# A change to a kernel

A Trainium2 kernel in raw Bass. Each change is traced through the code before it is run; then its result is given, and at the end why.

## The inputs

From the reference program:

~~~python
D_MODEL = 1024
BATCH = 1
SEQ = 256
DEPTH = 2
GRID_W = 64
CTX_LEN = 256
EPS = 1e-6
ROPE_THETA = 10000.0
Q_BLOCK = 128
FOURIER_WIDTH = D_MODEL // 4
FOURIER_GROUPS = 4
FOURIER_GROUP_DIM = FOURIER_WIDTH // FOURIER_GROUPS
DIFF_WIDTH = D_MODEL - FOURIER_WIDTH
DIFF_HEAD_DIM = 64
DIFF_V_DIM = 2 * DIFF_HEAD_DIM
DIFF_HEADS = DIFF_WIDTH // DIFF_V_DIM
IN_WIDTH_EVEN = 3 * DIFF_WIDTH + FOURIER_WIDTH
ATTN_SCALE = DIFF_HEAD_DIM ** -0.5
LAMBDA_STD = 0.1
CONV_WIDTH = 31
D_FF = -(-8 * D_MODEL // (3 * 256)) * 256
N_A_LAYERS = DEPTH // 2
N_B_LAYERS = DEPTH - N_A_LAYERS
D_RNN = D_MODEL
RG_HEADS = 4
RG_BLOCK = D_RNN // RG_HEADS
CONV_W = 4
RG_C = 8.0
HEAD_DIM = 128
N_HEADS = D_MODEL // HEAD_DIM
D_ATT = N_HEADS * HEAD_DIM
MOBA_BLOCK = 256
MOBA_TOPK = 3
Q_CHUNK = 16
NEG_INF = -1e30
_drawn_inputs = setup_inputs
def setup_inputs(seed=0):
    out = dict(first_inputs(seed))
    for name, value in second_inputs(seed + 1).items():
        if name != "x":
            out[name + "_2"] = value
    return out
def setup_inputs(seed=0):
    import zlib
    import numpy as np
    out = dict(_drawn_inputs(seed))
    spreads = {}
    factors = {'ev_lambda_q2': 8.0,
     'od_pw1_b': 8.0,
     'od_dw_b': 6.042,
     'od_ln_g': 3.55,
     'od_ln_b': 7.726,
     'od_pw2_b': 5.187,
     'norm_g_2': 5.685,
     'rg_conv_b_2': 7.574,
     'rg_b_a_2': 8.0,
     'rg_b_x_2': 8.0,
     'kv_norm_g_2': 8.0,
     'kv_mod_b_2': 8.0,
     'final_norm_g_2': 2.795}
    for name, (base, spread) in spreads.items():
        noise = np.random.default_rng([zlib.crc32(name.encode()), seed]).standard_normal(out[name].shape)
        drawn = base * np.exp(spread * noise) if base else spread * noise
        out[name] = jnp.asarray(drawn.astype(out[name].dtype))
    for name, factor in factors.items():
        out[name] = (out[name] * factor).astype(out[name].dtype)
    return out
~~~

## The kernel

This version passes the check below. Parts that the changes do not touch are left out, as marked.

~~~python
from contextlib import ExitStack
import concourse.bass as bass
from concourse import mybir
F32 = mybir.dt.float32
R32 = mybir.dt.float32r
BF16 = mybir.dt.bfloat16
ALU = mybir.AluOpType
ACT = mybir.ActivationFunctionType
AX_X = mybir.AxisListType.X
P = 128
D = 1024
KT = D // P
S = 256
# ... lines 14 to 20 left out
CONV = 31
WAVE = 272
RG_CONV = 4
# ... lines 24 to 30 left out
FCH = D_FF // 256
# ... lines 32 to 37 stand in the diff
_n = 0
# ... lines 39 to 56 left out
WHOLE = {"ss": NT, "ms": 1, "rstd": 1, "xn": NT, "tr": 2 * KT, "full": KT, "hi": KT, "lo": KT}
SPLIT = {"full": KT, "hi": KT, "lo": KT}
# ... lines 59 to 70 stand in the diff
_seen = {}
# ... lines 72 to 85 left out
def at(base, i=None, step=0):
    return base if i is None else i * step + base
def build(nc, t_in, out):
    with ExitStack() as ctx:
        sems = {}
        def sem(name):
            if name not in sems:
                sems[name] = ctx.enter_context(nc.semaphore(name))
            return sems[name]
        def seen(kind, stage, n):
            return sem(kind), STEPS_BEFORE[kind, stage] + n
        ARENA = 16512
        def place(name, shape, offset, dtype=F32):
            return nc.alloc_sbuf_tensor_at(name, shape, dtype, offset=ARENA + offset)
        KB = 1024
# ... lines 101 to 105 left out
        BIG = 116 * KB
# ... lines 107 to 109 left out
        S1 = 188 * KB
        xn = place("xn", [P, NT, D], S1)
        xfull = place("xfull", [P, KT, S], BIG + 40 * KB)
        gate = place("gate", [P, D], 196 * KB)
        SMALL = [200 * KB]
# ... lines 115 to 122 left out
        ident = small("ident", [P, P])
        ones = small("ones", [P, P])
# ... lines 125 to 128 left out
        FOUR_G = SMALL[0]
        four_g = small("four_g", [P, 2, 2, P])
        tap_waves = place("tap_waves", [P, 320], FOUR_G)
        few_waves = place("few_waves", [P, NT, 64], FOUR_G + 1280)
        job_rows = small("job_rows", [P, 256])
# ... lines 134 to 136 left out
        b_col = small("b_col", [P, KT])
# ... lines 138 to 140 left out
        neg_half = small("neg_half", [P, 12])
        lam_tmp = small("lam_tmp", [P, 8])
        mx = small("mx", [P, 2, 2])
        nb = small("nb", [P, 2, 2])
# ... lines 145 to 150 stand in the diff
        ada_rows = place("ada_rows", [P, 2, 512], BIG + 8 * KB)
        silu_pad = place("silu_pad", [P, KT, 32], BIG + 12 * KB)
        ada_sel = place("ada_sel", [P, 4], BIG + 13 * KB)
        ctx_junk = place("ctx_junk", [P, NT, D], BIG + 18 * KB)
        lam_in = place("lam_in", [P, 4, 64], BIG + 16 * KB)
# ... lines 156 to 173 left out
        four_c = place("four_c", [P, 2, P], BIG + 26 * KB)
        four_w = place("four_w", [P, 2, P], BIG + 27 * KB)
# ... lines 176 to 183 left out
        waves = place("waves", [P, NT, 256], BIG + 10 * KB)
        back = place("back", [P, 3, S], BIG + 12 * KB)
# ... lines 186 to 188 left out
        taps = place("taps", [P, D], BIG + 27 * KB)
# ... lines 190 to 198 left out
        bias_gate = place("bias_gate", [P, D], BIG + 34 * KB)
        RUP = S + RG_CONV - 1
# ... lines 201 to 217 left out
        kv_full = place("kv_full", [P, KT, S], BIG + 40 * KB)
# ... lines 219 to 224 stand in the diff
        a_landed = [sem(f"a_landed{i}") for i in range(N_ALAND)]
        s_hi, s_lo, s_used = sem("w_hi"), sem("w_lo"), sem("w_used")
        s_step, s_sums, s_rows = sem("job_step"), sem("job_sums"), sem("job_rows")
        s_red, s_cols = sem("job_turned"), sem("job_cols")
        def kview(w, n=None):
            return w.rearrange("(k p) n -> p k n", p=P)
        def pc(name, k=0, n=1):
            return pcol[:, COL[name] + k:COL[name] + k + n]
        def mc(v, k=0, n=KT):
            return mcol[:, v * KT + k:v * KT + k + n]
        block = ctx.enter_context(nc.Block())
        @block.sync
        def _(sp):
# ... lines 238 to 315 left out
                sp.dma_start(out[0, t * P:(t + 1) * P, :], xn[:, t, :]).then_inc(sem("stored"), 16)
# ... lines 317 to 327 stand in the diff
            def pow_tiles(stage):
                for t in range(NT):
                    pool.wait_ge(*seen("ms", stage, t + 1))
                    pool.tensor_tensor(rstd[:, t:t + 1], ms[:, t:t + 1], neg_half[:, t:t + 1], ALU.pow).then_inc(sem("rstd"), 1)
            def load_job(q, w, col, units=range(4), i=None):
                for j in units:
                    a = 4 * q + j
                    if a >= N_ALAND:
# ... lines 336 to 341 stand in the diff
            pow_half("n_ctx", NT)
            for q in range(3):
                load_job(q, ada[0], (q + 2) * D, range(2))
                if q == 2:
                    pool.wait_ge(sem("rot"), 16)
                    pool.dma_start(dft[:, :, :], t_in["k_dft"].rearrange("(t p) n -> p t n", p=P)).then_inc(sem("dft_in"), 16)
                load_job(q, ada[0], (q + 2) * D, range(2, 4))
# ... lines 349 to 387 stand in the diff
            load_job(12, mod[0], 2 * D, range(2, 4))
# ... lines 389 to 397 stand in the diff
                pool.dma_start(rg_w[n][:, :, :, :], t_in[name][0].rearrange("h (k p) j -> p h k j", p=P)).then_inc(sem(f"rg_w{n}"), 16)
# ... lines 399 to 405 left out
            load_job(16, mod[1], D, range(2))
# ... lines 407 to 412 stand in the diff
            def split_hi(u, i=None):
# ... lines 414 to 416 left out
                act.wait_ge(landed[n % N_LAND], at(32 * (n // N_LAND + 1), i, 32))
                if u >= N_SPLIT:
                    act.wait_ge(s_used, at(u - N_SPLIT + 1, i, 6))
# ... lines 420 to 427 stand in the diff
                    act.activation(junk[:, t, :], src[:, t, :], ACT.Square,
                                   accum_out=ss[:, t:t + 1]).then_inc(sem("ss"), 1)
            def half_squares(stage, residual_steps, ns=range(2 * NT), tiles_first=False):
                for n in ns:
                    t, c = (n // 2, n % 2) if tiles_first else (n % 2, n // 2)
                    act.wait_ge(sem("xres"), residual_steps + n + 1)
# ... lines 434 to 450 left out
            def gate_copy(stage, dst=None, b=4):
                dst = gate if dst is None else dst
                act.wait_ge(*seen("gmm", stage, 1))
                for h in range(2):
                    act.activation(dst[:, 512 * h:512 * h + 512], bank[b + h][:, :], ACT.Copy).then_inc(sem("gate"), 1)
# ... lines 456 to 464 left out
            def load_rows(g):
                r = 0
                for name, n in ROW_GROUPS[g]:
                    if name in ("mod_b_2_0", "mod_b_2_1"):
                        layer = int(name[-1])
# ... lines 470 to 475 left out
            act.dma_start(ident[:, :], t_in["k_ident"]).then_inc(sem("ident_in"), 16)
            load_rows(1)
# ... lines 478 to 497 stand in the diff
            act.activation(ada_rows[:, 1, :], bank[1][:, :], ACT.Copy).then_inc(sem("ada0_rows"), 1)
# ... lines 499 to 505 left out
                act.wait_ge(sem("turn"), n + 1)
# ... lines 507 to 517 left out
            for c in range(5):
# ... lines 519 to 536 left out
                if c >= 1:
# ... lines 538 to 543 stand in the diff
                        act.activation(k_ctx[:, t, :], bank[2 + t][:, :], ACT.Copy).then_inc(sem("in_act"), 1)
                if c == 3:
                    act.wait_ge(s_used, 8)
                    act.wait_ge(sem("turn"), 8)
                    for t in range(NT):
                        act.activation(k_ctx[:, t, 0:256], bank[2 + t][:, 0:256], ACT.Copy).then_inc(sem("in_act"), 1)
# ... lines 550 to 589 left out
            for f in range(2):
                act.wait_ge(sem("four_ft"), f + 1)
                act.activation(ftT[:, f, :], bank[f][:, :], ACT.Copy).then_inc(sem("four_fts"), 1)
            full_hi("sub", o_full, xT_hi, range(HEADS))
            act.wait_ge(sem("four_y"), 1)
            for f in range(2):
                act.activation(xT_hi[:, HEADS + f, :], bank[6][:, 256 * f:256 * f + 256], ACT.Copy).then_inc(sem("four_hi"), 1)
# ... lines 597 to 605 stand in the diff
# ... lines 606 to 610 left out
            def ffn(layer, loops, first_job):
# ... lines 612 to 625 left out
                done = 0
                for q, n in loops:
                    with act.Fori(0, n) as i:
                        for b in range(2):
# ... lines 630 to 634 left out
                            if b == 1:
                                job_copy(q, i)
                            split_hi(u + 4, i)
# ... lines 638 to 644 stand in the diff
                    gate_copy("final", bias_gate, 0)
                half_squares(after, steps, (2, 3)[:1 + layer], tiles_first=True)
            ffn(0, [(4, 5)], 4)
            def spectrum_out(c):
                act.wait_ge(sem("spec_mm"), c + 1)
                dst = spec[:, c, :] if c < 4 else few_spec[:, :]
# ... lines 651 to 657 left out
            tile_hi("n_pw1", xfull, xT_hi, BASE["pw1"] + 2, 4)
# ... lines 659 to 792 left out
            def gate_rows(c):
                act.wait_ge(s_used, base + 2 * c + 2)
                for t in range(NT):
                    act.activation(ag[:, t, 512 * (c - 2):512 * (c - 2) + 512], bank[t][:, :], ACT.Copy).then_inc(sem("att_in_rows"), 1)
# ... lines 797 to 827 left out
        def _(dve):
            count = [0]
            def link(ins):
                count[0] += 1
                ins.then_inc(sem("dve_chain"), 1)
                dve.wait_ge(sem("dve_chain"), count[0])
# ... lines 834 to 840 left out
            def job_units(q, units, i=None):
                c = 0 if JOBS[q] < V_MOD0 else 2
                for j in units:
                    dve.wait_ge(a_landed[j % 2], at(16 * (2 * q + j // 2 + 1), i, 32))
                    for e in range(2):
                        n = 2 * j + e
                        w = a_land[j % 2][:, e * D:e * D + D]
                        if n == 0:
                            if q >= 1:
                                dve.wait_ge(s_sums, at(q, i, 1))
                            ins = dve.tensor_scalar(job_sum[:, :], w, silu_c[:, c, n:n + 1], None, ALU.mult)
                        else:
                            dve.wait_ge(s_step, at(8 * q + n, i, 8))
                            ins = dve.scalar_tensor_tensor(out=job_sum[:, :], in0=w, scalar=silu_c[:, c, n:n + 1],
                                                           in1=job_sum[:, :], op0=ALU.mult, op1=ALU.add)
# ... lines 856 to 862 stand in the diff
                    dst = mcol[:, bass.ds(i * KT + v * KT, KT)]
                    bias = pcol[:, bass.ds(i * KT + (v * KT + (32 if v >= V_MOD0 else 0)), KT)]
                if q < 3:
                    dve.tensor_tensor(dst, COLS[:, 0:KT], bias, ALU.add).then_inc(s_cols, 1)
                    return
                turned = COLS[:, 0:256].rearrange("p (b g r) -> p g b r", b=2, g=4)[:, :, :, 0]
                dve.tensor_tensor(dst.rearrange("p (g b) -> p g b", g=4), turned, bias.rearrange("p (g b) -> p g b", g=4),
                                  ALU.add).then_inc(s_cols, 1)
# ... lines 871 to 894 left out
                    ins.then_inc(sem("full"), 1)
# ... lines 896 to 898 left out
            def gate_diag(stage, col, dst=None):
                g = (gate if dst is None else dst)[:, :].rearrange("p (k f) -> p k f", k=KT)
                dve.tensor_tensor(g, ident[:, :].unsqueeze(1).broadcast_to([P, KT, P]),
                                  col.unsqueeze(2).broadcast_to([P, KT, P]), ALU.mult).then_inc(sem("diag"), 1)
# ... lines 903 to 909 left out
                dve.tensor_tensor(x[:, t, cols], x[:, t, cols], part, ALU.add).then_inc(sem("xres"), 1)
# ... lines 911 to 942 left out
                                      a_col[:, k:k + 1], mc(shift, k, 1), ALU.mult, ALU.add).then_inc(sem("full"), 1)
# ... lines 944 to 969 left out
            full_lo("n_x", xfull, xT_hi, xT_lo, bank[4:8], lambda k: a_col[:, k:k + 1], lambda k: mc(0, k, 1))
# ... lines 971 to 977 stand in the diff
                dve.wait_ge(sem("cols_in"), 3)
                lam = pc("rg_lambda_2", 0, KT)
                link(dve.tensor_scalar(sp_c[:, 2, :], lam, -1.0, 0.0, ALU.mult, ALU.max))
                dve.scalar_tensor_tensor(out=sp_c[:, 0, :], in0=sp_c[:, 2, :], scalar=2.0, in1=lam,
                                         op0=ALU.mult, op1=ALU.add).then_inc(sem("sp_abs"), 1)
# ... lines 983 to 1029 left out
                    dve.wait_ge(sem("turn"), free)
# ... lines 1031 to 1053 left out
            job_units(0, (2,))
# ... lines 1055 to 1061 stand in the diff
            for n, (h, t) in enumerate(ITS):
# ... lines 1063 to 1094 left out
            for f in range(2):
# ... lines 1096 to 1104 stand in the diff
                if stage == "out":
# ... lines 1106 to 1112 stand in the diff
                residual(0, 1, 1, (s_used, BASE[stage] + 2))
# ... lines 1114 to 1123 left out
            def ffn(layer, loops, first_job, left):
# ... lines 1125 to 1136 left out
                if layer == 0:
                    job_units(3, (3,))
# ... lines 1139 to 1147 stand in the diff
                done = 0
                for q, n in loops:
                    with dve.Fori(0, n) as i:
                        for b in range(2):
# ... lines 1152 to 1161 left out
                            else:
# ... lines 1163 to 1165 left out
                                job_cols(q, i)
                                job_units(q + 1, (1,), i)
# ... lines 1168 to 1174 stand in the diff
                residual(*steps[1])
                tile_mean(("n_pw1", "n_final")[layer], 0, 2)
                if layer == 0:
                    tile_normed("n_pw1", 0)
                residual(*steps[2])
                return [steps[3]]
# ... lines 1181 to 1187 stand in the diff
                    dve.wait_ge(sem("pw1_u"), 2 * c)
                for t in range(NT):
                    dve.tensor_tensor(ag_tok[:, t, :], bank[2 * (c % 2) + t][:, :], pw1_bias[:, c, :], ALU.add).then_inc(sem("pw1_ag"), 1)
# ... lines 1191 to 1193 left out
                                      ALU.mult).then_inc(sem("pw1_u"), 1)
# ... lines 1195 to 1199 left out
                    dve.wait_ge(sem("conv_z"), 2 * c)
# ... lines 1201 to 1206 left out
                dve.tensor_tensor(z_re[:, cols], prod[:, 0:256], prod[:, 256:512], ALU.subtract).then_inc(sem("conv_z"), 1)
                dve.wait_ge(sem("conv_prod"), 3 * c + 3)
                dve.tensor_tensor(z_im[:, cols], cross[:, 0:256], cross[:, 256:512], ALU.add).then_inc(sem("conv_z"), 1)
            def few_times_taps(n, rows, after):
                dve.wait_ge(sem("few_mm"), n + 1)
                dve.wait_ge(sem("conv_z"), after)
# ... lines 1213 to 1253 left out
            for k in range(KT):
# ... lines 1255 to 1265 stand in the diff
            dve.wait_ge(*seen("gate", "final", 2))
# ... lines 1267 to 1269 left out
                    tile_mean("n_final", 1, 4)
                tile_normed("n_final", t)
# ... lines 1272 to 1327 left out
            for k in range(KT):
                dve.wait_ge(sem("rg_h"), k + 1)
                dve.wait_ge(*((sem("rg_g"), k // 2 + 1) if k < 4 else (sem("rg_turned"), 7 + (k - 4) // 2)))
                dve.tensor_tensor(y_full[:, k, :], uc[:, k, :], gT[:, k, :], ALU.mult).then_inc(sem("full"), 1)
                if k >= 1:
# ... lines 1333 to 1346 stand in the diff
                            lambda k: mc(V_MOD1, k, 1))
# ... lines 1348 to 1365 left out
            def a_out(n):
                h, t = A_ITS[n]
                b = n % 2
                dve.wait_ge(sem("a_pv"), n + 1)
# ... lines 1370 to 1376 stand in the diff
                    a_max(n + 1)
# ... lines 1378 to 1392 left out
            for k in range(KT):
# ... lines 1394 to 1400 stand in the diff
            tile_mean("n_last", 1, 4)
            dve.wait_ge(*seen("gate", "last", 2))
# ... lines 1403 to 1408 left out
        def _(pe):
# ... lines 1410 to 1428 left out
                        ins.then_inc(sem("part"), 1)
# ... lines 1430 to 1452 left out
            def gate_mm(stage, src=None, b=4):
                src = gate if src is None else src
                pe.wait_ge(*seen("diag", stage, 1))
                for h in range(2):
                    ins = pe.matmul(bank[b + h][:, :], ones[:, :], src[:, 512 * h:512 * h + 512], start=True, stop=True)
# ... lines 1458 to 1493 stand in the diff
                pe.transpose(dst[:, 0:n], prow[0:n, g, :], ident[0:n, 0:n]).then_inc(sem("prow_tr"), 1)
# ... lines 1495 to 1499 left out
            pe.wait_ge(sem("silu_pad"), 1)
# ... lines 1501 to 1534 left out
                        ins.then_inc(sem("turn"), 1)
# ... lines 1536 to 1539 left out
            for c in range(4):
                for side, (event, b) in enumerate(events[c]):
# ... lines 1542 to 1554 left out
                    if c == 1:
# ... lines 1556 to 1566 stand in the diff
                            ins = pe.matmul(bank[2][:, 256 * m + P * f:256 * m + P * f + P], four_c[:, m, :], four_w[:, f, :],
# ... lines 1568 to 1604 left out
            def late_value_products(src, j, ts=range(NT)):
                u = 8 + j
                unit_wait(u)
# ... lines 1608 to 1614 stand in the diff
# ... lines 1615 to 1619 left out
            for n in range(len(ITS)):
                if n + 2 < len(ITS):
# ... lines 1622 to 1628 stand in the diff
# ... lines 1629 to 1641 left out
                ins.then_inc(sem("four_ft"), 1)
# ... lines 1643 to 1655 left out
            def dense(stage, n_chunks, ready=None, after=None, before=None, parts=True, job=(), turn_banks=None,
                      norm_after=None, mid=None, within=None):
                for c in range(n_chunks):
# ... lines 1659 to 1676 left out
                    else:
                        for j in range(2):
                            unit_wait(u + j)
                            half(u + j, j, xT_hi, xT_lo, banks, s_used, ready if c == 0 else None,
                                 part=parts and n_chunks == 2)
                            if (c, j) == (0, 0) and mid is not None:
                                mid()
                            if within is not None:
# ... lines 1685 to 1691 stand in the diff
            dense("out", 2, "sub", mid=gate_mid("out"), norm_after="n_ffn0")
            def ffn(layer, loops, first_job):
# ... lines 1694 to 1712 left out
                            ins.then_inc(sem("part"), 1)
# ... lines 1714 to 1723 left out
# ... lines 1724 to 1730 stand in the diff
                done = 0
                for q, n in loops:
                    with pe.Fori(0, n) as i:
                        for b in range(2):
# ... lines 1735 to 1741 left out
                            if b == 1:
# ... lines 1743 to 1752 stand in the diff
# ... lines 1753 to 1762 left out
# ... lines 1763 to 1771 stand in the diff
# ... lines 1772 to 1781 left out
# ... lines 1782 to 1788 stand in the diff
# ... lines 1789 to 1801 left out
                pe.wait_ge(sem("conv_z"), 2 * c + 2)
# ... lines 1803 to 1843 left out
                    pe.wait_ge(sem("conv_z"), 6)
# ... lines 1845 to 1872 left out
            for c in range(4):
                if c == 0:
                    first_chunk("n_rg", BASE["rg_in"], AFTER_FFN)
                for j in range(2 if c else 0):
# ... lines 1877 to 1883 left out
                    if (c, j) == (1, 1):
                        job_sums(15)
# ... lines 1886 to 1892 stand in the diff
# ... lines 1893 to 1967 left out
# ... lines 1968 to 1974 stand in the diff
# ... lines 1975 to 1988 left out
def constants():
    import numpy as np
    ident = np.eye(P, dtype=np.float32)
    grid_w = 64
    inv = np.float32(10000.0) ** (-np.arange(0, 32, 2, dtype=np.float32) / np.float32(32))
    row = np.repeat(np.arange(S // grid_w, dtype=np.float32), grid_w)
# ... lines 1995 to 2014 left out
        rows = np.zeros((first.shape[0], 32))
        rows[:, 0:few.size], rows[:, 16:16 + few.size] = first, second
        return rows
    waves = np.concatenate([np.cos(angle(many, tok)), -np.sin(angle(many, tok))], axis=1).astype(np.float32)
    cos_f, sin_f = np.cos(angle(few, tok)), np.sin(angle(few, tok))
    few_waves = np.concatenate([packed(cos_f, -sin_f), packed(sin_f, cos_f)], axis=1).astype(np.float32)
    cos_t, sin_t = np.cos(angle(few, tap)), np.sin(angle(few, tap))
    tap_waves = np.concatenate([np.cos(angle(many, tap)), np.sin(angle(many, tap)), packed(cos_t, cos_t), packed(sin_t, sin_t)],
                               axis=1).astype(np.float32)
    times = np.where((np.arange(WAVE // 2 + 1) % (WAVE // 2)) == 0, 1.0, 2.0) / WAVE
    back = np.stack([(np.cos(angle(many, tok)) * times[many]).T, (-np.sin(angle(many, tok)) * times[many]).T,
                     np.tile(packed(cos_f * times[few], -sin_f * times[few]).T, (4, 1))]).astype(np.float32)
# ... lines 2027 to 2040 left out
~~~

## The check

Each version is built for the chip and then run in the instruction-level simulator with its race detector on. The run must end, and the outputs must be finite and agree with the reference within bounds. A version can fail by a data race, a semaphore race, a deadlock, NaN or inf, wrong values, a read of memory that it has not written, or a refusal by the build. The simulator fills memory that was never written with NaN and refuses most reads of bytes that still belong to an earlier tile. The race detector takes semaphore waits and drains, with what follows from them, as order. Queue order serves between TensorE's matmuls and transposes, except in the row-tile case below; on another engine it does not order a compute instruction's write after an earlier compute instruction's read, whatever the distance. It also counts as data races, when nothing orders them, two engines on one PSUM bank and 32-partition quadrant, reads included; two matmuls from different row tiles of one tiling mode into one bank and quadrant; and two Pool instructions in which different Q7 cores both read or both write the same 16 partitions, the cores being counted from each operand's start partition. A wait on an engine's compute instruction covers its earlier compute instructions. Most reads of SBUF or PSUM bytes last written under another tensor's name are refused, padding included.

## Change 1, to the kernel above

~~~diff
--- before.py
+++ after.py
@@ -32,6 +32,18 @@
 NEG = -1e30
 V_MOD0, V_KV, V_MOD1 = 12, 15, 17
 JOBS = list(range(2, 20))
+GATES = {0: "out", 3: "ffn0", 6: "pw2", 9: "ffn1", 12: "rg_out", 17: "att_out"}
+ROW_ONLY = (0, 3, 9, 17)
+SPREADS = ["out", "ffn0", "pw2", "pw2b", "ffn1", "rg_out", "att_out"]
+BIASES_IN = {0: 1, 3: 3, 6: 3, 9: 7, 12: 7, 17: 7}
+def gate_landed(name):
+    return 16 * SPREADS.index(name) + 16
+def rows_upto(q):
+    return sum(p not in (1, 2) for p in range(q + 1))
+def cols_upto(q):
+    return sum(p not in ROW_ONLY for p in range(q + 1))
+def turned_upto(q):
+    return sum(p not in ROW_ONLY and p > 2 for p in range(q + 1))
 STAGES = [("in", 10), ("out", 4), ("ffn0", 3 * FCH), ("pw1", 8), ("pw2", 4), ("ffn1", 3 * FCH),
           ("rg_in", 8), ("rg_out", 4), ("kv", 8), ("att_in", 8), ("att_out", 4)]
 BASE = {}
@@ -59,12 +71,12 @@
 TILED = {"ss": 2 * NT, "ms": NT, "rstd": NT, "xn": NT, "tr": NT * KT, "full": NT * KT, "hi": NT * KT, "lo": NT * KT}
 RESCALED = {"ss": 2 * NT, "ms": NT, "rstd": NT, "xn": NT}
 GATED = {"diag": 1, "gmm": 1, "gate": 2}
-PRODUCT = {**GATED, "part": 2}
+PRODUCT = {"part": 2}
 STEPS = [("n_x", WHOLE), ("n_ctx", WHOLE),
          ("sub", {"ss": 12, "ms": 1, "rstd": 1, "xn": NT, "tr": 2 * HEADS, "full": HEADS, "hi": HEADS, "lo": HEADS}),
-         ("out", PRODUCT), ("n_ffn0", TILED), ("ffn0", {**GATED, "part": 3}), ("n_pw1", TILED),
+         ("out", PRODUCT), ("n_ffn0", TILED), ("ffn0", {"part": 3}), ("n_pw1", TILED),
          ("ln", {"ms": 1, "rstd": 1, **SPLIT}), ("pw2", PRODUCT),
-         ("pw2b", GATED), ("n_ffn1", TILED), ("ffn1", {**GATED, "part": 3}), ("n_final", RESCALED), ("final", GATED),
+         ("n_ffn1", TILED), ("ffn1", {"part": 3}), ("n_final", RESCALED), ("final", GATED),
          ("n_rg", {**TILED, "ss": NT}), ("rg", SPLIT), ("rg_out", PRODUCT), ("n_kv", TILED), ("n_att", {"tr": 2 * KT, **SPLIT}),
          ("ao", {"tr": 2 * KT, "hi": KT, "lo": KT}), ("att_out", PRODUCT), ("n_last", RESCALED), ("last", GATED)]
 STEPS_BEFORE = {}
@@ -145,6 +157,11 @@
         esum = small("esum", [P, 2, 2])
         rsum = small("rsum", [P, 2, 2])
         sp_c = small("sp_c", [P, 8, KT])
+        kept_rows = place("kept_rows", [P, 5 * 256], BIG + 17 * KB)
+        row_bias = {0: place("row_bias0", [P, 256], S1 + 7 * KB), 3: place("row_bias3", [P, 256], BIG + 22 * KB),
+                    6: place("row_bias6", [P, 256], BIG + 23 * KB), 9: place("row_bias9", [P, 256], BIG + 22 * KB),
+                    12: place("row_bias12", [P, 256], BIG + 23 * KB), 17: place("row_bias17", [P, 256], FOUR_G + 1024)}
+        pw2b_rows = place("pw2b_rows", [P, 256], BIG + 17 * KB)
         prow = place("prow", [P, 3, P], 112 * KB)
         ctx_x = place("ctx_x", [P, NT, D], BIG)
         ctx_full = place("ctx_full", [P, KT, S], BIG)
@@ -219,6 +236,8 @@
         last_gate = place("last_gate", [P, D], BIG)
         tmp = place("tmp", [P, 2, 512], BIG + 9 * KB)
         sq_half = place("sq_half", [P, 2, 512], BIG + 13 * KB)
+        gate_dram = {name: nc.dram_tensor(f"gate_{name}", (1, D), F32, kind="Internal").ap()
+                     for name in (*GATES.values(), "pw2b")}
         bank = [ctx.enter_context(nc.psum_tensor(f"bank{i}", [P, 512], F32)) for i in range(8)]
         COLS = bank[7]
         landed = [sem(f"w_landed{i}") for i in range(N_LAND)]
@@ -317,11 +336,11 @@
             sp.wait_ge(sem("stored"), 16 * NT)
         @block.gpsimd
         def _(pool):
-            pool.memset(silu_pad[:, :, :], 0.0).then_inc(sem("silu_zero"), 1)
-            pool.memset(ones[:, :], 1.0).then_inc(sem("ones"), 1)
-            pool.memset(neg_half[:, :], -0.5).then_inc(sem("ones"), 1)
-            pool.memset(four_w[:, :, :], 0.0).then_inc(sem("four_zero"), 1)
-            pool.wait_ge(sem("ones"), 2)
+            pool.memset(silu_pad[:, :, :], 0.0).then_inc(sem("filled"), 1)
+            pool.memset(ones[:, :], 1.0).then_inc(sem("filled"), 1)
+            pool.memset(neg_half[:, :], -0.5).then_inc(sem("filled"), 1)
+            pool.memset(four_w[:, :, :], 0.0).then_inc(sem("filled"), 1)
+            pool.wait_ge(sem("filled"), 3)
             def pow_half(stage, n):
                 pool.wait_ge(*seen("ms", stage, 1))
                 pool.tensor_tensor(rstd[:, 0:n], ms[:, 0:n], neg_half[:, 0:n], ALU.pow).then_inc(sem("rstd"), 1)
@@ -336,6 +355,30 @@
                         pool.wait_ge(s_step, at(2 * (a - N_ALAND) + 2, i, 8))
                     pool.dma_start(a_land[j % 2][:, :].rearrange("p (k n) -> p k n", k=2),
                                    kview(w)[:, 2 * j:2 * j + 2, bass.ds(col, D)]).then_inc(a_landed[j % 2], 16)
+            def load_bias(q, src):
+                for g in range(4):
+                    pool.dma_start(row_bias[q][32 * g:32 * g + 32, :],
+                                   src[:, 256 * g:256 * g + 256].broadcast_to([32, 256])).then_inc(sem("row_bias_in"), 16)
+            def gate_rows(q):
+                pool.wait_ge(sem("row_bias_in"), 64 * BIASES_IN[q])
+                if q in (6, 12):
+                    pool.wait_ge(sem("rows_kept"), 5 * (q // 6))
+                    pool.wait_ge(s_cols, cols_upto(q + 2))
+                    src = kept_rows[:, 512:768]
+                else:
+                    pool.wait_ge(s_rows, rows_upto(q))
+                    src = job_rows[:, :]
+                pool.tensor_tensor(job_rows[:, :], src, row_bias[q][:, :], ALU.add).then_inc(sem("gate_rows"), 1)
+            def spread(rows, dst, name):
+                row = gate_dram[name]
+                for g in range(4):
+                    pool.dma_start(row[0:1, 256 * g:256 * g + 256], rows[32 * g:32 * g + 1, :]).then_inc(sem("gate_out"), 16)
+                pool.wait_ge(sem("gate_out"), 4 * gate_landed(name))
+                pool.dma_start(dst[:, :], row[0:1, :].broadcast_to([P, D])).then_inc(sem("gate_in"), 16)
+            def load_gate(q):
+                pool.wait_ge(sem("gate_rows"), SPREADS.index(GATES[q]) + 1)
+                spread(job_rows, gate, GATES[q])
+            ada_b, mod_b = t_in["ada_b"], t_in["mod_b_2"]
             ada = [t_in["ada_w"][n] for n in range(2)]
             mod = [t_in["mod_w_2"][n] for n in range(2)]
             pow_half("n_x", NT)
@@ -349,39 +392,68 @@
             load_job(3, ada[0], 5 * D, range(2))
             pool.wait_ge(sem("rot"), 16)
             pool.dma_start(mask[:, :], t_in["k_mask"]).then_inc(sem("mask_in"), 16)
+            pool.wait_ge(sem("turn"), 12)
+            load_bias(0, ada_b[0:1, 2 * D:3 * D])
+            gate_rows(0)
             pow_half("sub", 12)
+            pool.wait_ge(sem("four_ft"), 2)
+            load_gate(0)
             load_job(3, ada[0], 5 * D, range(2, 4))
             def zero_ffn():
                 pool.memset(zeros[:, :], 0.0).then_inc(sem("zeros"), 1)
             pow_tiles("n_ffn0")
             load_job(4, ada[1], 0, range(2))
             zero_ffn()
+            load_bias(3, ada_b[0:1, 5 * D:6 * D])
+            load_bias(6, ada_b[1:2, 2 * D:3 * D])
             pool.wait_ge(*seen("lo", "sub", HEADS))
             pool.wait_ge(sem("four_y"), 1)
-            pool.dma_start(taps[0:CONV, :], t_in["od_dw_w"][0]).then_inc(sem("taps_in"), 16)
-            pool.dma_start(tap_waves[0:CONV, :], t_in["k_tap_waves"]).then_inc(sem("taps_in"), 16)
-            pool.dma_start(few_waves[:, :, :], t_in["k_few_waves"].rearrange("(t p) n -> p t n", p=P)).then_inc(sem("taps_in"), 16)
+            pool.dma_start(taps[0:CONV, :], t_in["od_dw_w"][0]).then_inc(sem("conv_in"), 16)
+            pool.dma_start(tap_waves[0:CONV, :], t_in["k_tap_waves"]).then_inc(sem("conv_in"), 16)
+            pool.dma_start(few_waves[:, :, :], t_in["k_few_waves"].rearrange("(t p) n -> p t n", p=P)).then_inc(sem("conv_in"), 16)
             for h in range(2):
                 for c in range(4):
                     pool.dma_start(pw1_bias[:, c, 256 * h:256 * h + 256],
-                                   t_in["od_pw1_b"][0:1, D * h + 256 * c:D * h + 256 * c + 256].broadcast_to([P, 256])).then_inc(sem("pw1_bias_in"), 16)
+                                   t_in["od_pw1_b"][0:1, D * h + 256 * c:D * h + 256 * c + 256].broadcast_to([P, 256])).then_inc(sem("conv_in"), 16)
+            gate_rows(3)
+            pool.wait_ge(sem("xres"), 4)
+            load_gate(3)
             with pool.Fori(0, 5) as i:
                 load_job(4, ada[1], i * D, range(2, 4), i)
                 load_job(5, ada[1], i * D + D, range(2), i)
+            gate_rows(6)
             load_job(9, ada[1], 5 * D, range(2, 4))
             pow_tiles("n_pw1")
             pool.wait_ge(sem("xres"), 8)
             pool.wait_ge(*seen("ss", "n_pw1", 2 * NT))
-            pool.dma_start(waves[:, :, :], t_in["k_waves"].rearrange("(t p) n -> p t n", p=P)).then_inc(sem("waves_in"), 16)
-            pool.dma_start(back[:, :, :], t_in["k_back"].rearrange("c p n -> p c n")).then_inc(sem("waves_in"), 16)
+            pool.dma_start(waves[:, :, :], t_in["k_waves"].rearrange("(t p) n -> p t n", p=P)).then_inc(sem("conv_in"), 16)
+            pool.dma_start(back[:, :, :], t_in["k_back"].rearrange("c p n -> p c n")).then_inc(sem("conv_in"), 16)
+            pool.wait_ge(sem("pw1_u"), 8)
+            load_gate(6)
+            pool.wait_ge(sem("conv_z"), 8)
+            for g in range(4):
+                pool.dma_start(pw2b_rows[32 * g:32 * g + 32, :],
+                               t_in["od_pw2_b"][0:1, 256 * g:256 * g + 256].broadcast_to([32, 256])).then_inc(sem("row_bias_in"), 16)
             pow_half("ln", NT)
-            pool.wait_ge(*seen("gate", "pw2b", 2))
+            pool.wait_ge(sem("row_bias_in"), 64 * 4)
+            pool.tensor_tensor(pw2b_rows[:, :], pw2b_rows[:, :], job_rows[:, :], ALU.mult).then_inc(sem("gate_rows"), 1)
+            pool.wait_ge(*seen("full", "ln", KT))
+            pool.wait_ge(sem("gate_rows"), 4)
+            pool.wait_ge(sem("gate_in"), gate_landed("pw2"))
+            spread(pw2b_rows, bias_gate, "pw2b")
+            load_bias(9, ada_b[1:2, 5 * D:6 * D])
+            load_bias(12, mod_b[0:1, 2 * D:3 * D])
+            load_bias(17, mod_b[1:2, 2 * D:3 * D])
+            pool.wait_ge(sem("gate_in"), gate_landed("pw2b"))
             for n in range(2 * NT):
                 t, cols = n // 2, slice(512 * (n % 2), 512 * (n % 2) + 512)
                 pool.tensor_tensor(x[:, t, cols], x[:, t, cols], bias_gate[:, cols], ALU.add).then_inc(sem("x_bias"), 1)
             load_job(10, mod[0], 0, range(2))
             pow_tiles("n_ffn1")
             zero_ffn()
+            gate_rows(9)
+            pool.wait_ge(sem("xres"), 12)
+            load_gate(9)
             with pool.Fori(0, 2) as i:
                 load_job(10, mod[0], i * D, range(2, 4), i)
                 load_job(11, mod[0], i * D + D, range(2), i)
@@ -389,9 +461,11 @@
             for q in (13, 14):
                 load_job(q, t_in["kv_mod_w_2"], (q - 13) * D)
             load_job(15, mod[1], 0)
+            gate_rows(12)
             pow_tiles("n_final")
             pow_tiles("n_rg")
             pool.wait_ge(sem("xres"), 16)
+            load_gate(12)
             pool.memset(ru_pad[:, :, 0:RG_CONV - 1], 0.0).then_inc(sem("ru_zero"), 1)
             for n, name in enumerate(("rg_w_a_2", "rg_w_x_2")):
                 pool.wait_ge(s_step, 8 * 16 - 2 + 2 * n)
@@ -407,6 +481,9 @@
             pow_tiles("n_kv")
             load_job(16, mod[1], D, range(2, 4))
             load_job(17, mod[1], 2 * D)
+            gate_rows(17)
+            pool.wait_ge(sem("xres"), 20)
+            load_gate(17)
             pow_tiles("n_last")
         @block.scalar
         def _(act):
@@ -420,8 +497,14 @@
                 act.activation(w_hi[u % N_SPLIT][:, :], w_land[n % N_LAND][:, :], ACT.Copy).then_inc(s_hi, 1)
             def job_copy(q, i=None):
                 act.wait_ge(s_sums, at(q + 1, i, 1))
-                if q > 3:
-                    act.wait_ge(s_red, at(q - 3, i, 1))
+                if q >= 4:
+                    act.wait_ge(s_cols, at(cols_upto(q - 1), i, 1))
+                    done = GATES[max(p for p in GATES if p < q and (i is None or p != q))]
+                    act.wait_ge(sem("gate_in"), gate_landed(done))
+                elif q == 3:
+                    act.wait_ge(sem("gate_in"), gate_landed("out"))
+                if i is not None:
+                    act.activation(kept_rows[:, bass.ds(i * 256, 256)], COLS[:, 256:512], ACT.Copy).then_inc(sem("rows_kept"), 1)
                 act.activation(job_rows[:, :], COLS[:, 256:512], ACT.Copy).then_inc(s_rows, 1)
             def norm_square(stage, src, junk):
                 for t in range(NT):
@@ -478,20 +561,20 @@
             act.wait_ge(sem("cols_in"), 1)
             act.activation(silu_c[:, :, :], pcol[:, COL["c"]:COL["c"] + 24].rearrange("p (c k) -> p c k", c=3),
                            ACT.Silu).then_inc(sem("silu_c"), 1)
-            act.wait_ge(sem("silu_zero"), 1)
+            act.wait_ge(sem("filled"), 1)
             act.activation(silu_pad[:, :, 0:2], pcol[:, COL["c"]:COL["c"] + 16].rearrange("p (c k) -> p k c", c=2),
                            ACT.Silu).then_inc(sem("silu_pad"), 1)
             load_rows(2)
             act.dma_start(rope[:, :, :, :], t_in["k_rope"].rearrange("(t p) c d -> p t c d", p=P)).then_inc(sem("rope_in"), 16)
             act.wait_ge(sem("x_in"), 16)
             norm_square("n_x", x, xn)
-            act.dma_start(four_c[:, :, :], t_in["k_dft64"].rearrange("c p n -> p c n")).then_inc(sem("four_in"), 16)
-            act.wait_ge(sem("four_zero"), 1)
+            act.dma_start(four_c[:, :, :], t_in["k_dft64"].rearrange("c p n -> p c n")).then_inc(sem("consts_in"), 16)
+            act.wait_ge(sem("filled"), 4)
             for g in range(4):
                 r = 64 * (g % 2)
-                act.dma_start(four_w[r:r + 64, g // 2, r:r + 64], t_in["ev_fourier_w"][0, g]).then_inc(sem("four_in"), 16)
+                act.dma_start(four_w[r:r + 64, g // 2, r:r + 64], t_in["ev_fourier_w"][0, g]).then_inc(sem("consts_in"), 16)
             for n, name in enumerate(("ev_lambda_q1", "ev_lambda_k1", "ev_lambda_q2", "ev_lambda_k2")):
-                act.dma_start(lam_in[:, n, :], t_in[name][0:1, :].broadcast_to([P, 64])).then_inc(sem("lam_in"), 16)
+                act.dma_start(lam_in[:, n, :], t_in[name][0:1, :].broadcast_to([P, 64])).then_inc(sem("consts_in"), 16)
             act.wait_ge(sem("ada0_used"), ADA0 // 2)
             act.activation(ada_rows[:, 0, :], bank[0][:, :], ACT.Copy).then_inc(sem("ada0_rows"), 1)
             act.wait_ge(sem("ada0_used"), ADA0)
@@ -538,6 +621,8 @@
                     turns(c - 1)
                 if c in (2, 3):
                     split_hi(2 * c + 3)
+                if c == 3:
+                    job_copy(0)
                 if c == 2:
                     act.wait_ge(s_used, 6)
                     for t in range(NT):
@@ -597,9 +682,6 @@
             def dense_out(stage, after, residual_steps):
                 split_hi(BASE[stage] + 2)
                 split_hi(BASE[stage] + 3)
-                gate_copy(stage)
-                if stage == "pw2":
-                    gate_copy("pw2b", bias_gate, 6)
                 if stage == "att_out":
                     gate_copy("last", last_gate, 6)
                 split_hi(BASE[stage] + 4)
@@ -638,7 +720,6 @@
                             hidden_hi(c, i)
                     done += n
                 split_hi(base + 3 * FCH + 1)
-                gate_copy(f"ffn{layer}", b=0)
                 after, steps = ("n_pw1", "n_final")[layer], 4 + 8 * layer
                 half_squares(after, steps, (0, 1), tiles_first=True)
                 if layer == 1:
@@ -856,7 +937,7 @@
                         ins.then_inc(s_step, 1)
             def job_cols(q, i=None):
                 v = JOBS[q]
-                dve.wait_ge(*((s_sums, q + 1) if q < 3 else (s_red, at(q - 2, i, 1))))
+                dve.wait_ge(*((s_sums, q + 1) if q < 3 else (s_red, at(turned_upto(q), i, 1))))
                 if i is None:
                     dst, bias = mcol[:, v * KT:v * KT + KT], pcol[:, v * KT + (32 if v >= V_MOD0 else 0):][:, 0:KT]
                 else:
@@ -971,7 +1052,7 @@
             split_lo(1)
             def lambda_dots():
                 rows_turned(2, bank[3])
-                dve.wait_ge(sem("lam_in"), 64)
+                dve.wait_ge(sem("consts_in"), 144)
                 for n in range(2):
                     dve.tensor_tensor_reduce(lam_junk[:, n, :], lam_in[:, 2 * n, :], lam_in[:, 2 * n + 1, :], 1.0, 0.0,
                                              ALU.mult, ALU.add, lam_tmp[:, n:n + 1]).then_inc(sem("lam_dot"), 1)
@@ -1055,7 +1136,6 @@
             split_lo(8)
             job_units(0, (3,))
             take(3)
-            job_cols(0)
             split_lo(9)
             softplus_lambda()
             row_max(0)
@@ -1096,9 +1176,7 @@
                 dve.tensor_tensor(xT_lo[:, HEADS + f, :], bank[6][:, 256 * f:256 * f + 256],
                                   xT_hi[:, HEADS + f, :].bitcast(F32), ALU.subtract).then_inc(sem("four_lo"), 1)
             job_cols(2)
-            dve.wait_ge(s_cols, 3)
-            dve.wait_ge(sem("four_ft"), 2)
-            gate_diag("out", mc(2))
+            dve.wait_ge(s_cols, cols_upto(2))
             def dense_residual(stage, after):
                 split_lo(BASE[stage] + 2)
                 split_lo(BASE[stage] + 3)
@@ -1106,7 +1184,7 @@
                     job_units(3, (0, 1))
                 if stage == "pw2":
                     job_units(9, (2, 3))
-                dve.wait_ge(*seen("gate", stage, 2))
+                dve.wait_ge(sem("gate_in"), gate_landed(stage))
                 if stage == "pw2":
                     dve.wait_ge(sem("x_bias"), 2 * NT)
                 residual(0, 0, 0, seen("part", stage, 1))
@@ -1139,9 +1217,6 @@
                 hidden(0)
                 split_lo(base + 3)
                 hidden_lo(0)
-                job_cols(first_job - 1)
-                dve.wait_ge(s_cols, first_job)
-                gate_diag(f"ffn{layer}", mc(6 * layer + 5))
                 if layer == 1:
                     gate_diag("final", pc("final_g", 0, KT), bias_gate)
                 job_units(first_job, range(2))
@@ -1168,7 +1243,7 @@
                     done += n
                 split_lo(base + 3 * FCH + 1)
                 name = f"ffn{layer}"
-                dve.wait_ge(*seen("gate", name, 2))
+                dve.wait_ge(sem("gate_in"), gate_landed(name))
                 steps = [(c, t, 2 + 2 * c + t, seen("part", name, 2 * t + c + 1) if (t, c) != (1, 1) else (s_used, base + 3 * FCH))
                          for t in range(NT) for c in range(2)]
                 residual(*steps[0])
@@ -1181,7 +1256,7 @@
             left = ffn(0, [(4, 5)], 4, left)
             mod_cols(pc("mix_norm_g", KT, KT), 7)
             tile_operand("n_pw1", xfull, xT_hi, xT_lo, 6, AFTER_FFN, left, BASE["pw1"] + 2)
-            dve.wait_ge(sem("pw1_bias_in"), 16 * 8)
+            dve.wait_ge(sem("conv_in"), 176)
             def glu(c):
                 dve.wait_ge(s_used, BASE["pw1"] + 2 * c + 2)
                 if c >= 1:
@@ -1255,11 +1330,6 @@
                 dve.wait_ge(*seen("hi", "ln", k + 1))
                 dve.tensor_tensor(xT_lo[:, k, :], xfull[:, k, :], xT_hi[:, k, :].bitcast(F32),
                                   ALU.subtract).then_inc(sem("lo"), 1)
-            gate_diag("pw2", mc(8))
-            link(dve.tensor_tensor(b_col[:, :], mc(8), pc("od_pw2_b", 0, KT), ALU.mult))
-            bg = bias_gate[:, :].rearrange("p (k f) -> p k f", k=KT)
-            dve.tensor_tensor(bg, ident[:, :].unsqueeze(1).broadcast_to([P, KT, P]),
-                              b_col[:, :].unsqueeze(2).broadcast_to([P, KT, P]), ALU.mult).then_inc(sem("diag"), 1)
             mod_cols(pc("ffn_norm_g", KT, KT), 10)
             left = dense_residual("pw2", "n_ffn1")
             left = ffn(1, [(10, 5)], 10, left)
@@ -1333,14 +1403,13 @@
                     rg_low(k - 1)
             rg_low(KT - 1)
             split_lo(base + 9)
-            gate_diag("rg_out", mc(V_MOD0 + 2))
             mod_cols(pc("kv_norm_g_2", 0, KT), V_KV + 1)
             left = dense_residual("rg_out", "n_kv")
             tile_operand("n_kv", kv_full, xT_hi, xT_lo, V_KV, AFTER_DENSE, left, BASE["kv"] + 2)
             for stage in ("kv", "att_in"):
                 if stage == "att_in":
                     job_cols(16)
-                    dve.wait_ge(s_cols, 17)
+                    dve.wait_ge(s_cols, cols_upto(16))
                     mod_cols(pc("norm_g_2", KT, KT), V_MOD1 + 1)
                     dve.wait_ge(s_used, BASE["att_in"])
                     full_lo("n_att", kv_full, xT_hi, xT_lo, bank[2:6], lambda k: a_col[:, k:k + 1],
@@ -1370,7 +1439,6 @@
                 dve.tensor_scalar(ao[:, t, h * P:h * P + P], bank[6 + b][:, 0:P], rsum[:, b, 0:1], None,
                                   ALU.mult).then_inc(sem("a_o"), 1)
             split_lo(BASE["att_in"] + 6)
-            job_cols(17)
             a_max(0)
             for n in range(len(A_ITS)):
                 if n + 1 < len(A_ITS):
@@ -1394,7 +1462,6 @@
                 dve.wait_ge(*seen("hi", "ao", k + 1))
                 dve.tensor_tensor(xT_lo[:, k, :], bank[4 + k // 2][:, 256 * (k % 2):256 * (k % 2) + 256],
                                   xT_hi[:, k, :].bitcast(F32), ALU.subtract).then_inc(sem("lo"), 1)
-            gate_diag("att_out", mc(V_MOD1 + 2))
             gate_diag("last", pc("final_norm_g_2", 0, KT), last_gate)
             left = dense_residual("att_out", "n_last")
             residual(*left[0])
@@ -1458,36 +1525,33 @@
                 ins.then_inc(sem("gmm"), 1)
             def gate_mid(stage):
                 def mid():
-                    gate_mm(stage)
                     if stage == "out":
                         pe.wait_ge(sem("four_lo"), 2)
-                    if stage == "pw2":
-                        gate_mm("pw2b", bias_gate, 6)
                     if stage == "att_out":
                         gate_mm("last", last_gate, 6)
                 return mid
             def job_reduce(q):
                 pe.wait_ge(s_step, 8 * q + 8)
-                if q >= 1:
-                    pe.wait_ge(s_cols, q)
+                pe.wait_ge(*((s_rows, 1) if q == 1 else (s_cols, cols_upto(q - 1))))
                 for k in range(KT):
                     ins = pe.matmul(COLS[:, k:k + 1], job_sum[:, k * P:k * P + P], ones[:, 0:1], start=True, stop=True)
                 ins.then_inc(s_sums, 1)
             def job_sums(q, i=None):
                 pe.wait_ge(s_step, at(8 * q + 8, i, 8))
                 if q >= 1:
-                    pe.wait_ge(s_cols, at(q, i, 1))
+                    pe.wait_ge(s_cols, at(cols_upto(q - 1), i, 1))
+                    pe.wait_ge(s_rows, at(rows_upto(q - 1), i, 1))
                 for g in range(4):
                     ins = pe.matmul(COLS[32 * g:32 * g + 32, 256:512], ones[:, 0:32], job_sum[:, 256 * g:256 * g + 256],
                                     start=True, stop=True)
                 ins.then_inc(s_sums, 1)
             def job_turn(q, i=None):
-                pe.wait_ge(s_rows, at(q - 2, i, 1))
+                pe.wait_ge(s_rows, at(rows_upto(q), i, 1))
                 for b in range(2):
                     ins = pe.transpose(COLS[:, P * b:P * b + P], job_rows[:, P * b:P * b + P], ident[:, :])
                 ins.then_inc(s_red, 1)
             pe.wait_ge(sem("ident_in"), 16)
-            pe.wait_ge(sem("ones"), 2)
+            pe.wait_ge(sem("filled"), 3)
             def turn_rows(g, dst):
                 pe.wait_ge(sem(f"prow{g}"), 16 * len(ROW_GROUPS[g]))
                 n = sum(k for _, k in ROW_GROUPS[g])
@@ -1556,11 +1620,11 @@
                         pe.wait_ge(*seen("full", "n_ctx", KT))
                     if c >= 1 and side == 0:
                         turn_heads(c - 1)
-                    if c >= 3 and side == 0:
-                        job_reduce(c - 3)
+                    if c == 3 and side == 0:
+                        job_sums(0)
                 if c == 0:
                     turn_rows(2, bank[3])
-                    pe.wait_ge(sem("four_in"), 16 * 5)
+                    pe.wait_ge(sem("consts_in"), 144)
                     pe.wait_ge(sem("ada0_cols"), 2)
                     for m in range(2):
                         for f in range(2):
@@ -1608,7 +1672,7 @@
                 hi, lo = (xT_hi, xT_lo) if src == 0 else (ctxT_hi, ctxT_lo)
                 return half(u, j, hi, lo, bank[6:8], s_used if src == 0 and 1 in ts else None, None, ts)
             pe.wait_ge(sem("turn_out"), 8)
-            pe.wait_ge(s_cols, 1)
+            pe.wait_ge(s_rows, 1)
             late_value_products(1, 0)
             pe.wait_ge(sem("rot"), 16)
             pe.wait_ge(sem("v_lat"), 2)
@@ -1622,7 +1686,7 @@
                     scores(n + 2)
                 turn_diff(n)
                 if n == 6:
-                    pe.wait_ge(s_cols, 2)
+                    pe.wait_ge(s_cols, cols_upto(1))
                 if n >= 1:
                     diff_v(n - 1)
                 if n == 0:
@@ -1685,7 +1749,7 @@
                                 within(c, j)
                             if (c, j) == job[:2]:
                                 job_sums(job[2])
-                            if job and (c, j) == (job[0], 1):
+                            if job and (c, j) == (job[0], 1) and job[2] not in GATES:
                                 job_turn(job[2])
                     if after is not None:
                         after(c)
@@ -1724,7 +1788,6 @@
                 first_chunk(f"n_ffn{layer}", base, AFTER_DENSE, True)
                 job_sums(first_job - 1)
                 turn_hidden(0)
-                job_turn(first_job - 1)
                 pe.wait_ge(sem("zeros"), layer + 1)
                 for n in range(4):
                     pe.matmul(bank[2 + n][:, :], zeros[0:1, 0:P], zeros[0:1, :], start=True, stop=False)
@@ -1743,10 +1806,8 @@
                                 job_turn(q, i)
                     done += n
                 pe.wait_ge(sem("hid"), 2 * (off + FCH))
-                gate_mm(f"ffn{layer}", b=0)
                 down(FCH - 1, base + 3 * FCH - 1, None, True)
                 if layer == 1:
-                    pe.wait_ge(*seen("gate", "ffn1", 2))
                     gate_mm("final", bias_gate, 0)
             ffn(0, [(4, 5)], 4)
             def turn_pair(stage, src, free):
@@ -1763,9 +1824,9 @@
                 return after
             def spectrum(c):
                 if c == 0:
-                    pe.wait_ge(sem("taps_in"), 48)
+                    pe.wait_ge(sem("conv_in"), 176)
                 if c == 1:
-                    pe.wait_ge(s_cols, 9)
+                    pe.wait_ge(s_cols, cols_upto(8))
                 if c >= 2:
                     pe.wait_ge(sem("spec_out"), c - 1)
                 if c < 4:
@@ -1782,7 +1843,7 @@
             def to_waves(c):
                 pe.wait_ge(sem("pw1_u"), 2 * c + 2)
                 if c == 0:
-                    pe.wait_ge(sem("waves_in"), 32)
+                    pe.wait_ge(sem("conv_in"), 208)
                 if c >= 2:
                     pe.wait_ge(sem("conv_z"), 2 * (c - 1))
                 for h in range(2):
@@ -1886,7 +1947,7 @@
                 turn_pair("rg_in", rg_tok, rg_free)(c)
                 if c == 1:
                     job_turn(15)
-                    pe.wait_ge(s_cols, 16)
+                    pe.wait_ge(s_cols, cols_upto(15))
                     rg_gate_mm(0)
                     rg_gate_mm(1)
             pe.wait_ge(sem("rg_in_tok"), 8)
@@ -1968,7 +2029,7 @@
             gate_group(0)
             gate_group(1)
             pe.wait_ge(sem("att_in_turned"), 4)
-            pe.wait_ge(s_cols, 18)
+            pe.wait_ge(s_rows, rows_upto(17))
             a_scores(0)
             a_scores(1)
             for g in range(2, 16):
~~~

### Trace

1. The hunks, in order.
- Helpers: GATES, ROW_ONLY, SPREADS, BIASES_IN and the count functions. STEPS loses the gate counts of six stages and the "pw2b" entry.
- New SBUF tensors: kept_rows (5 KiB at BIG+17K), six row_bias tensors (1 KiB each), pw2b_rows (BIG+17K). New DRAM tensors: gate_dram.
- Pool: four memsets now count on "filled". New load_bias, gate_rows, spread and load_gate. taps_in, pw1_bias_in and waves_in become one semaphore, "conv_in".
- Act: job_copy gets new waits and a kept_rows copy; job_copy(0) is added at c == 3; four_in and lam_in become "consts_in"; the gate copies go.
- DVE: job_cols(0), job_cols(first_job - 1) and job_cols(17) go, with the gate diagonals; residuals wait on gate_in.
- PE: gate_mm calls go; job_sums(0) replaces job_reduce(0); the counts use the new functions; waits move to conv_in, consts_in and filled.

2. Do the count functions agree with the increments? Jobs 0, 3, 9 and 17 no longer make columns. cols_upto(3) = 2 (jobs 1 and 2), and loop trip i of q = 4 waits `at(cols_upto(q - 1), i, 1)`: 2, then 4 at i = 2, then 6 at i = 4, and cols_upto(8) = 7. For q = 10, cols_upto(9) = 7, then 7 to 11, with cols_upto(14) = 12. Rows: rows_upto(3) = 2, so job_turn waits 3 to 7 for jobs 4 to 8. Turns: turned_upto(4) = 1 and turned_upto(10) = 6, because jobs 4 to 8 gave five. These match the printed increments.

3. Is job_rows overwritten too early? job_copy(3) waits gate_in 16. job_copy(4) takes p = 3, "ffn0", 32. job_copy(9) takes "pw2", 48; job_copy(10) takes "ffn1", 80; job_copy(15) takes "rg_out", 96. Each follows the DMA read of job_rows, because spread waits gate_out before it issues the gate_in DMA. The extra pool multiply by job_rows for pw2b precedes x_bias, which the pw2 residual awaits, and first_chunk of n_ffn1 needs that residual before job_sums(9). This closes.

4. Does job 6 or 12 take the right row? kept_rows slot 2 holds loop trip i = 2, which is job 6 or 12. gate_rows waits rows_kept 5 or 10 and s_cols 7 or 12, so the last turn of job_rows is over before Pool writes there. Bias columns agree: JOBS[6] = 8 is ada[1] at 2D, and JOBS[12] = 14 is mod[0] at 2D.

5. Can Pool block the loop that feeds it? load_gate(0) stands before load_job(3, …, range(2, 4)). It needs s_rows 1 and four_ft 2, neither of which needs job 3. Unit 2 needs s_step 26, from units (0, 1) of job 3, which DVE does before its gate_in wait. load_gate(3) needs xres 4 and s_rows 2, both before the job loop. No cycle appears in the printed lines.

6. Are the small semaphores counted safely? "filled" is incremented by Pool instructions only, and a wait covers earlier ones. consts_in has 1 + 4 + 4 = 9 DMAs, 144, and both waits ask for 144, the whole total. row_bias_in: gate_rows(0) waits 64 before another is issued; gate_rows(3) waits 192 of 192; the pw2b multiply waits 256 of 256; then gate_rows(9) waits 448 of 448. gate_in: xres 4 stands behind the DVE wait for 16, so the next increment follows it; pw2 and pw2b are waited explicitly. The consts_in and row_bias_in waits are full totals.

7. Is conv_in likewise a full total at each wait? The first batch is taps, tap_waves and few_waves (3) and pw1_bias (2 × 4 = 8): 11 DMAs, 176. The second batch is waves and back: 2 DMAs, 32, total 208. The waits are DVE `dve.wait_ge(sem("conv_in"), 176)` before glu, PE 176 in spectrum(0), and PE 208 in to_waves(0). The 208 wait is the whole total. The 176 waits are not, if the second batch can be issued before they pass.

8. What holds the second batch back? Pool passes `pow_tiles("n_pw1")`, `pool.wait_ge(sem("xres"), 8)` and `seen("ss", "n_pw1", 2 * NT)`, then issues waves and back. Those come from the ffn0 residual on DVE and the squares on Act. The DVE 176 wait stands after `left = ffn(0, …)`, mod_cols and tile_operand, so xres 8 does not imply it. Between the batches Pool waits on rows, xres, gate_out, s_step and s_cols; no printed line waits on conv_in.

9. Does issue order save it? The Trainium skill's DMA page says that completion is not FIFO per issuing engine, and that two DMAs in flight sharing one semaphore can fill each other's count. Here nine of the first eleven DMAs plus waves and back give 9 × 16 + 32 = 176. The wait then passes with two loads, for instance two pw1_bias parts, not landed. The elapsed time of ffn0 is no ordering. Before the change the three groups had separate semaphores, each waited at its full 48, 128 or 32.

10. What follows from it? DVE reads `pw1_bias[:, c, :]` and PE reads taps, both behind a count that other increments can meet. The same gap leaves those reads unordered with their DMAs, but the ambiguous wait is the cause.

11. Remaining places. row_bias0 at S1+7K lies over xn[:, 1, 768:1024], which the 768-wide sub stage does not use; Pool's later rstd increments put its read before the next full xn write. row_bias9 and row_bias12 reuse the bytes of 3 and 6 after gate_rows counts 2 and 3 were awaited. The tensors around BIG+17K during the convolution are left out, so their overlap with pw2b_rows cannot be read here. The final gate_mm uses banks 0 and 1 behind the hid wait.

12. Forecast: the gate rewrite's counts hold where printed. The merged conv_in semaphore is the fault: its 176 wait can be met by the waves and back increments, on any schedule, since no order exists. A semaphore race should be reported first.

Verdict before the run: it fails with a semaphore race (chance of passing: 6 in 100).

### Result

The version passed the check. It also gave the right result on a Trainium2 chip.

## Why change 1 passed

A near version failed with a data race:

~~~text
RaceCondition: Single-core race (core 0)
READ(mcol_73) without proper synchronization with prior op WRITE(mcol_73) which is DVE instruction #240, but this READ is only synchronized with DVE instructions through #235.
Prior Instruction I-2747 : DVE TensorTensor wait:S[job_sums]>=3 out=[dt.float32@mcol_73_set+32:[[160, 128], [1, 8]]] in=[dt.float32@bank7_set:[[512, 128], [1, 8]], dt.float32@pcol_72_set+32:[[384, 128], [1, 8]]] op=AluOpType.add  update:S[job_cols]++1
[cut]
~~~

From that version to this one:

~~~diff
--- before.py
+++ after.py
@@ -1177,4 +1177,5 @@
                                   xT_hi[:, HEADS + f, :].bitcast(F32), ALU.subtract).then_inc(sem("four_lo"), 1)
             job_cols(2)
+            dve.wait_ge(s_cols, cols_upto(2))
             def dense_residual(stage, after):
                 split_lo(BASE[stage] + 2)
~~~

The deciding line is `dve.wait_ge(s_cols, cols_upto(2))`, right after `job_cols(2)`. Job 2 has `JOBS[2]` = 4, so its columns go to `mcol` at offset 32; only jobs 1 and 2 make columns by then, so `cols_upto(2)` is 2. Without the line the checker reports a READ of `mcol_73` after a TensorTensor write at `+32` with `update:S[job_cols]++1`, ordered only through DVE #235. The reader is cut from the message; likely the DVE scale for `n_ffn0`, since the shift, `JOBS[1]` = 3, lies at offset 24. The earlier kernel had `dve.wait_ge(s_cols, 3)` there, in front of `gate_diag("out", mc(2))`; removing the diagonal must not remove the wait. The rule: one DVE instruction's write needs a wait or an explicit drain before a later DVE read of it.

The forecast's risk, `conv_in` at 176, is likely closed by job loads. After the first eleven DMAs Pool issues load 18 (job 4, unit 2), and before reusing its buffer waits `s_step`, which DVE raises only after `a_landed`. The Trainium skill's DMA page says all 16 engines post a SWDGE increment, each landing after every earlier write from that engine. So 176 has arrived before `waves` is issued. That the checker reasons this way is not run.

The trace in hindsight. Step 8 went wrong. It lists `s_step` among Pool's waits but does not follow it, and closes on "no printed line waits on conv_in". The chain is printed: `pool.wait_ge(s_step, at(2 * (a - N_ALAND) + 2, i, 8))` in `load_job`, the DVE wait on `a_landed[j % 2]` before each step, and the job 4 and 5 loads issued on the same Pool queue between the two batches. Step 9 then cites "not FIFO per issuing engine", a consequence the page draws for HWDGE, and omits its SWDGE sentence that all 16 engines post, together with the strong ordering of each increment. Step 10 and the verdict in step 12 fall with it; no such second fault is seen in the passing version. The arithmetic 9 × 16 + 32 = 176 is right but assumes the batches overlap. No step visited `dve.wait_ge(s_cols, cols_upto(2))`: step 2 checked counts, not which wait protects the `mcol` columns once the diagonal beside it was removed.

To carry over. When DMAs issued from GpSimd are merged onto one semaphore, check whether a later load on that queue, already waited for in full, orders the batches before calling the count ambiguous. When a consumer is deleted beside a wait, check which later reads that wait also covered.
